# A change to a kernel

A Trainium2 kernel in raw Bass. Each change is traced through the code before it is run; then its result is given, and at the end why.

## The inputs

From the reference program:

~~~python
D_MODEL = 1024
BATCH = 1
SEQ = 256
DEPTH = 2
N_A_LAYERS = DEPTH // 2
N_B_LAYERS = DEPTH - N_A_LAYERS
D_FF = 2816
FFN_HALF = 0.5
EPS = 1e-6
MEM_TOKENS = 256
MEM_HEADS = 4
MEM_HEAD_DIM = 64
MEM_WIDTH = MEM_HEADS * MEM_HEAD_DIM
MIX_WIDTH = D_MODEL - MEM_WIDTH
CONV_CH = MIX_WIDTH
CONV_WIDTH = 3
MLA_HEADS = 6
QK_NOPE_DIM = 128
QK_ROPE_DIM = 64
QK_HEAD_DIM = QK_NOPE_DIM + QK_ROPE_DIM
V_HEAD_DIM = 128
Q_LORA_RANK = 384
KV_LORA_RANK = 256
ROPE_THETA = 10000.0
Q_BLOCK = 128
MEM_LEN = 256
D_RG = 1024
RG_BLOCKS = 4
RG_BLOCK = D_RG // RG_BLOCKS
RG_C = 8.0
CONV_W = 4
D_ML = 1024
ML_HEADS = 4
ML_HEAD_DIM = D_ML // ML_HEADS
ML_CHUNK = 128
D_XA = 1024
XA_HEADS = 4
XA_HEAD_DIM = D_XA // XA_HEADS
N_BRANCH = 3
N_IN = 2 * D_RG + 2 * D_ML + 2 * ML_HEADS + D_XA + N_BRANCH * D_MODEL
D_FF_2 = 3584
N_EXPERTS = 8
TOP_K = 2
MOE_BLOCK = 128
N_DENSE = (DEPTH + 1) // 2
N_MOE = DEPTH // 2
_drawn_inputs = setup_inputs
def setup_inputs(seed=0):
    out = dict(first_inputs(seed))
    for name, value in second_inputs(seed + 1).items():
        if name != "x":
            out[name + "_2"] = value
    return out
def setup_inputs(seed=0):
    import zlib
    import numpy as np
    out = dict(_drawn_inputs(seed))
    spreads = {}
    factors = {'mem_norm_g': 8.0,
     'g_mem_q': 8.0,
     'g_mem_k': 8.0,
     'g_q_lora': 8.0,
     'g_q_nope': 8.0,
     'g_q_rope': 8.0,
     'kv_norm_g': 6.234,
     'g_ckv': 7.4,
     'g_k_nope': 8.0,
     'g_k_rope': 8.0,
     'conv_rg_b_2': 182.032,
     'rg_b_a_2': 200.0,
     'rg_b_x_2': 200.0,
     'conv_ml_b_2': 11.475,
     'ml_b_i_2': 64.0,
     'ml_norm_g_2': 23.34,
     'mem_norm_g_2': 8.0,
     'b_merge_2': 3.699,
     'router_b_2': 39.36,
     'conv_rg_w_2': 22.352,
     'rg_w_a_2': 64.0,
     'rg_w_x_2': 64.0,
     'rg_lambda_2': 64.0,
     'norm_ffn_g_2': 8.0,
     'w_br_rg_2': 8.0}
    for name, (base, spread) in spreads.items():
        noise = np.random.default_rng([zlib.crc32(name.encode()), seed]).standard_normal(out[name].shape)
        drawn = base * np.exp(spread * noise) if base else spread * noise
        out[name] = jnp.asarray(drawn.astype(out[name].dtype))
    for name, factor in factors.items():
        out[name] = (out[name] * factor).astype(out[name].dtype)
    return out
~~~

## The kernel

This version passes the check below. Parts that the changes do not touch are left out, as marked.

~~~python
from contextlib import ExitStack
import numpy as np
import concourse.bass as bass
from concourse import mybir
F32 = mybir.dt.float32
F32R = mybir.dt.float32r
I32 = mybir.dt.int32
ACT = mybir.ActivationFunctionType
ALU = mybir.AluOpType
AXX = mybir.AxisListType.X
PARTS = 128
TOK = 256
TT = TOK // PARTS
D = 1024
KT = D // PARTS
EPS = 1e-6
MEM_HEADS, MEM_HD = 4, 64
MEM_W = MEM_HEADS * MEM_HD
CONV_CH = D - MEM_W
CT = CONV_CH // PARTS
MLA_HEADS, NOPE, ROPE, VHD = 6, 128, 64, 128
Q_LORA, KV_LORA = 384, 256
QLT, KVT = Q_LORA // PARTS, KV_LORA // PARTS
D_FF, D_FF2 = 2816, 3584
HEADS, HD = 4, 256
EXPERTS = 8
SLOTS = 128
CHUNK = 512
NCHUNK = D_FF2 // CHUNK
UNIT = 16 * PARTS
BODY = 6
RING = 3
HALVES = 3
HALF = UNIT // 2
NEG = -1e30
TWO_PI = 2.0 * np.pi
def unit_plan():
    plan = []
    ffn = 3 * (D_FF // 256)
    plan += [("memkv0", 2), ("ffn00", ffn), ("conv_in", 10), ("out0", 4), ("ffn01", ffn)]
    plan += [("dkv", 1), ("kr", 1), ("uk", 1), ("uv", 1), ("memkv1", 2), ("ffn10", ffn),
             ("mla_in", 3), ("uq", 2), ("out1", 4), ("ffn11", ffn)]
    for l in range(2):
        plan += [(f"kv{l}", 8), (f"mu{l}", 4), (f"xq{l}", 4), (f"ax{l}", 4), (f"gx{l}", 4),
                 (f"wq{l}", 1), (f"wk{l}", 1), (f"wv{l}", 1), (f"ay{l}", 4), (f"mo{l}", 4),
                 (f"wa{l}", 1), (f"brx{l}", 4), (f"wx{l}", 1), (f"gr{l}", 4), (f"gm{l}", 4),
                 (f"brr{l}", 4), (f"brm{l}", 4), (f"wo{l}", 4)]
        if l == 0:
            plan += [("ffn2", 3 * (D_FF2 // 256))]
    total = sum(n for _, n in plan)
    plan += [("pad", -total % BODY)]
    start, at = {}, 0
    for name, n in plan:
        start[name] = at
        at += n
    return plan, start, at
PLAN, START, DENSE_UNITS = unit_plan()
def is_split(name):
    return name[:3] == "ffn" or name in ("conv_in", "mla_in") or name[:2] in ("xq", "gx", "ax", "ay", "gr", "mu", "mo", "gm")
def is_parted(name):
    return is_split(name) or name == "kv1" or name[:2] in ("br", "wo")
def layer_order(l):
    runs = [("kv", 0, 8) if l else ("kv", 5, 3), ("mu", 0, 4), ("xq", 0, 4), ("ax", 0, 4), ("gx", 0, 4), ("wv", 0, 1), ("ay", 0, 1),
            ("wq", 0, 1), ("ay", 1, 1), ("wk", 0, 1), ("ay", 2, 1), ("wa", 0, 1), ("ay", 3, 1), ("mo", 0, 4),
            ("brx", 0, 1), ("wx", 0, 1), ("brx", 1, 3), ("gr", 0, 4), ("gm", 0, 4), ("brm", 0, 4), ("brr", 0, 4),
            ("wo", 0, 4)]
    return [(f"{name}{l}", first, n) for name, first, n in runs]
def unit_order():
# ... lines 69 to 82 left out
STREAM, UNIT_OF = [], []
# ... lines 84 to 97 left out
def stretches():
    out, u = [], RING
    while u < ORDERED:
        n = 1
        while u + n < ORDERED and SPLIT[u + n - RING] == SPLIT[u - RING] and STREAM[u + n] == STREAM[u] + n:
# ... lines 103 to 107 left out
def param_plan():
    cols = [("norm_g", 6 * KT), ("mem_norm_g", 2 * KT), ("g_mem_q", 2), ("g_mem_k", 2), ("conv_w", 3 * CT),
# ... lines 110 to 115 left out
    at, out = 0, {}
    for name, n in cols:
        out[name] = (at, n)
        at += n
    return out, at
PARAM, PARAM_COLS = param_plan()
GAINS = 6 * KT
def const_plan():
    cols = [("ident", PARTS), ("ones", 256), ("blocks", PARTS), ("rot", PARTS), ("before", PARTS),
            ("slot", PARTS), ("causal", TT * TOK), ("causal_t", TT * TOK), ("pick", HEADS * TOK),
            ("inv_freq", 1), ("eps", 1), ("lower", EXPERTS * EXPERTS)]
    at, out = 0, {}
    for name, n in cols:
        out[name] = (at, n)
        at += n
    return out, at
CONST, CONST_COLS = const_plan()
def constants():
    c = np.zeros((PARTS, CONST_COLS), np.float32)
    def put(name, a):
        at, n = CONST[name]
        c[:, at:at + n] = a.reshape(PARTS, n)
# ... lines 138 to 143 left out
        if m % 64 < 32:
            rot[m + 32, m] = -1.0
        else:
            rot[m - 32, m] = 1.0
    put("rot", rot)
    put("before", (p[:, None] < p[None, :]).astype(np.float32))
    put("slot", np.broadcast_to(p[None, :].astype(np.float32), (PARTS, PARTS)))
    own = p[:, None] + PARTS * np.arange(TT)[None, :]
    other = np.arange(TOK)
    put("causal", np.where(other[None, None, :] <= own[:, :, None], 0.0, NEG))
    put("causal_t", np.where(other[None, None, :] >= own[:, :, None], 0.0, NEG))
    pick = np.zeros((PARTS, HEADS, TOK), np.float32)
    for h in range(HEADS):
        pick[h, h, :] = 1.0
    put("pick", pick)
    put("inv_freq", (np.float32(10000.0) ** (-np.arange(0, ROPE, 2, dtype=np.float32) / np.float32(ROPE)))[p % 32])
    put("eps", np.full(PARTS, EPS))
    e = np.arange(EXPERTS)
    put("lower", np.broadcast_to((e[None, :] < e[:, None]).astype(np.float32), (PARTS, EXPERTS, EXPERTS)))
    return c
class Tally(dict):
    def add(self, name, n):
        self[name] = self.get(name, 0) + n
        return self[name]
    def now(self, name):
        return self.get(name, 0)
def two_blocks(nc, stream, experts, params, consts, positions, x_in, mem1, mem2, out):
    mem2_in = mem2
    ctx = ExitStack()
    with ctx:
        def sb(name, shape, dt=F32):
            return ctx.enter_context(nc.sbuf_tensor(name, shape, dt))
        def sem(name):
            return ctx.enter_context(nc.semaphore(name))
# ... lines 178 to 185 stand in the diff
        with nc.sbuf_tensor("lent", [PARTS, 2 * RING, KT * (TOK + 3)], F32) as lent:
            pass
        expert_parts = sb("expert_parts", [PARTS, 2 * RING, KT * (TOK + 3)], F32R)
        kept_pages, lent_pages = (0, 1, 2, 3, 6, 7), (4, 5, 9, 10, 11, 8)
        page_of = {i: kept[:, kept_pages.index(i), :] for i in kept_pages}
        page_of.update({i: lent[:, lent_pages.index(i), :] for i in lent_pages})
        par = sb("par", [PARTS, PARAM_COLS])
        con = sb("con", [PARTS, CONST_COLS])
        rs = sb("rs", [PARTS, 6 * TOK])
        sg = sb("sg", [PARTS, 2, 512])
        hid = sb("hid", [PARTS, 2, 512])
        at_s, at_p = hid[:, 0, :], hid[:, 1, :]
        at_t = sb("at_t", [PARTS, 512])
        small = sb("small", [PARTS, 6])
        gate_w = sb("gate_w", [PARTS, 2 * KT, 32 + HEADS])
        small_odd = sb("small_odd", [PARTS, 6])
        q_scale = sb("q_scale", [PARTS, 4 * MLA_HEADS])
        lamt = sb("lamt", [PARTS, 7, 2 * KT])
        rt = sb("rt", [PARTS, 7, 2 * EXPERTS])
        picks = sb("picks", [PARTS, 2 * TT, 2 * EXPERTS + 1])
        mark = sb("mark", [1, 4])
        sq_sum = sb("sq_sum", [PARTS, TOK])
        cnt = sb("cnt", [1, 2], I32)
        bank = [ctx.enter_context(nc.psum_tensor(f"bank{i}", [PARTS, 512], F32)) for i in range(8)]
        def page(i, tiles=KT, width=TOK):
            return page_of[i][:, 0:tiles * width].rearrange("p (k t) -> p k t", k=tiles)
        def padded(i, tiles, pad):
            return page_of[i][:, 0:tiles * (TOK + pad)].rearrange("p (k t) -> p k t", k=tiles)
        def P(name, i=0, n=1):
            at = PARAM[name][0] + i
            return par[:, at:at + n]
        def C(name, i=0, n=None):
            at, size = CONST[name]
            return con[:, at + i:at + i + (size if n is None else n)]
        X, H, SQ = page(0), page(1), page(2)
        ones = C("ones", 0, PARTS)
        flight = ((at_s, at_p, small), (sg[:, 0, :], sg[:, 1, :], small_odd))
        pick = C("pick").rearrange("p (h t) -> p h t", h=HEADS)
        unit_full = [sem(f"unit_full{i}") for i in range(RING)]
        unit_done = sem("unit_done")
# ... lines 226 to 237 left out
        expert_full = [sem(f"expert_full{i}") for i in range(BODY - RING)]
# ... lines 239 to 345 left out
            wait(eng, bank_read[b], p // 3 + 1)
        def ffn_unit(u0, i):
            return u0 if type(i) is int and i == 0 else u0 + 3 * i - 1
        def by_pairs(eng, n, peel, body):
            for i in range(peel):
                body(i, i % 2)
            pairs = (n - peel) // 2
            with eng.Fori(0, pairs) as r:
                for s in range(2):
                    body(2 * r + (peel + s), s)
            for i in range(peel + 2 * pairs, n):
                body(i, i % 2)
        def two(b):
            return b[:, :].rearrange("p (m t) -> p m t", m=2)
        def tokens(i, width):
            return page_of[i][:, 0:TT * width].rearrange("p (m c) -> p m c", m=TT)
        EU0 = ORDERED
        turned_in = (4, 5, 0, 1)
        def MEM_HALF(a, h):
            return a[64 * (h % 2):64 * (h % 2) + 64, h // 2, :]
        mem_raw, mem_n = page(3), (page(5), page(9))
        rs_x, rs_m, rs_xx = rs[:, 4 * TOK:5 * TOK], rs[:, 3 * TOK:4 * TOK], rs[:, 5 * TOK:6 * TOK]
        mem_k, mem_v, mem_q = page(10)[:, 4:6, :], page(10)[:, 6:8, :], page(11)[:, 6:8, :]
        Y_conv, Y_mla = page(5), page(7)
        gate_c, conv_u, conv_y = page(6, CT), padded(7, CT, 2), page(8, CT)
        k_nope, k_rot, k_rope = page(8)[:, 0:6, :], page(8)[:, 6:7, :], page(8)[:, 7:8, :]
        v_mla = tokens(11, MLA_HEADS * VHD)
        angle = page(10)
        sin_t, cos_t = angle[:, 1, :], angle[:, 2, :]
        c_kv, c_q, q_nope = page(7)[:, 0:2, :], page(7)[:, 2:5, :], page(9, MLA_HEADS)
        q_rope, q_rot = page(3)[:, 0:3, :], page(3)[:, 3:6, :]
        rs_flat, sg_flat = rs, sg[:, :, :].rearrange("p a b -> p (a b)")
        mem2 = page(4)
        def part(i):
            return expert_parts[:, lent_pages.index(i), 0:KT * TOK].rearrange("p (k t) -> p k t", k=KT)
        def tiles(hi, lo):
            return [[a[:, k, :] for k in range(KT)] for a in (hi, lo)]
        mem2_hi, mem2_lo = part(9), part(10)
        yx_hi = [a[:, :, :].rearrange("p i (j t) -> p (i j) t", j=2) for a in (hid_hi, hid_lo)]
        yx_parts = ([yx_hi[k // 4][:, k % 4, :] for k in range(KT)], tiles(part(8), part(8))[0])
        ml_parts, rg_parts, merged_parts = tiles(part(4), part(11)), tiles(part(5), part(9)), tiles(part(4), part(10))
        xk, xv, xq, gx = page(5), tokens(6, D), page(8), page(10)
        merged = gx
        ax, ay, gr = padded(9, KT, 3), page(7), page(3)
        mu, mo, gml = padded(7, KT, 3), page(3), page(8)
        rg_c, rg_r, rg_i, rg_a = page(6), page(9), page(5), page(1)
        ml_c, ml_q, ml_k, ml_v = page(3), page(11), page(4), tokens(5, D)
        ml_h = ml_y = ml_q
        rows = page(2)
        x2 = tokens(3, D)
        onehot = page(7, 4, SLOTS)
        scat, gate_slot = half_hi[:, 0, 0:TOK], small[:, 0:1]
        ye_hi, ye_lo = (a[:, :, :].rearrange("p a b -> p (a b)") for a in (hid_hi, hid_lo))
        scat_bank = (2, 4, 5, 6)
        xs_hi, xs_lo = (h_hi[:, 4 * i:4 * i + 4, :].rearrange("p k t -> p (k t)").rearrange("p (k s) -> p k s", k=KT)
                        for i in range(2))
        hT_hi, hT_lo = (h_lo[:, 4 * i:4 * i + 4, :].rearrange("p k t -> p (k t)").rearrange("p (i c) -> p i c", i=2)
                        for i in range(2))
        expert_ring = [ring[:, i, :] for i in range(RING)] + [page_of[i][:, 0:UNIT] for i in (6, 8, 2)]
        w_hi = [expert_parts[:, i, 0:UNIT] for i in range(RING)]
        w_lo = [expert_parts[:, RING, 0:UNIT], expert_parts[:, RING + 1, 0:UNIT],
                half_lo[:, 0:2, :].rearrange("p h c -> p (h c)")]
        @block.sync
        def _(sp):
            def first_unit(s):
                sp.dma_start(ring[:, s, :], stream[STREAM[s], :, :]).then_inc(unit_full[s], 16)
            sp.dma_start(X, x_in).then_inc(x_loaded, 16)
            sp.dma_start(par[:, 0:GAINS], params[:, 0:GAINS]).then_inc(gains_loaded, 16)
            first_unit(0)
            first_unit(1)
            sp.dma_start(con[:], consts).then_inc(loaded, 16)
            first_unit(2)
            sp.dma_start(par[:, GAINS:], params[:, GAINS:]).then_inc(loaded, 16)
            sp.dma_start(mem_raw, mem1).then_inc(mem_in, 16)
            def reload(u, r=0):
                if SPLIT[u - RING]:
                    sp.wait_ge(lo_ready, 2 * BODY * r + 2 * (RANK[u - RING] + 1))
                else:
                    sp.wait_ge(unit_done, BODY * r + (u - RING + 1))
                at = STREAM[u] if type(r) is int else bass.ds(BODY * r + STREAM[u], 1)
                sp.dma_start(ring[:, u % RING, :], stream[at, :, :]).then_inc(unit_full[u % RING], 16)
            for u0, n in stretches():
                loops = n // BODY if n >= 2 * BODY else 0
                if loops:
                    with sp.Fori(0, loops) as r:
                        for s in range(BODY):
                            reload(u0 + s, r)
                for u in range(u0 + BODY * loops, u0 + n):
                    reload(u)
            def expert_in(s, r):
                full = unit_full[s] if s < RING else expert_full[s - RING]
                sp.dma_start(expert_ring[s], experts[s if type(r) is int else bass.ds(BODY * r + s, 1), :, :]).then_inc(full, 16)
            def expert_load(s, r, before=0):
                sp.wait_ge(moe_lo, 2 * BODY * r + 2 * (before + s - BODY + 1))
                expert_in(s, r)
# ... lines 441 to 444 left out
            for s in range(RING):
                sp.wait_ge(lo_ready, 2 * (RANK[EU0 + s - RING] + 1))
# ... lines 447 to 463 left out
        def _(pool):
            pool.dma_start(angle[:, 0, :].bitcast(I32), positions).then_inc(pos_loaded, 16)
            def low(u, r=0):
                for s in range(2):
                    h = 2 * RANK[u] + s
                    pool.wait_ge(hi_ready, 2 * BODY * r + (h + 1))
                    nc.gpsimd.tensor_tensor(half_lo[:, h % HALVES, :], ring[:, u % RING, s * HALF:(s + 1) * HALF],
                                            half_hi[:, h % HALVES, :].bitcast(F32), ALU.subtract).then_inc(lo_ready, 1)
            def lows(u0, n):
                if not SPLIT[u0]:
                    return
                loops = n // BODY if n >= 2 * BODY else 0
                if loops:
                    with pool.Fori(0, loops) as r:
                        for s in range(BODY):
                            low(u0 + s, r)
                for u in range(u0 + BODY * loops, u0 + n):
                    low(u)
            u = 0
            for name, first, n in RUNS:
                lows(u, n)
                u += n
        @block.tensor
        def _(pe):
            t = Tally()
            mm = nc.tensor.matmul
            def unit(u, r=0):
                pe.wait_ge(unit_full[u % RING], 16 * (BODY // RING) * r + 16 * (u // RING + 1))
                return ring[:, u % RING, :]
            def half(u, s, r=0):
                h = 2 * RANK[u] + s
                pe.wait_ge(lo_ready, 2 * BODY * r + (h + 1))
                return half_hi[:, h % HALVES, :], half_lo[:, h % HALVES, :]
            def products(dst, w_hi, w_lo, x_hi, x_lo, start, stop, shared=False):
# ... lines 498 to 503 stand in the diff
                    for k in range(KT):
# ... lines 505 to 512 stand in the diff
                    w_hi, w_lo = half(u, s)
                    if ready:
                        ready(s)
                    for m in range(2):
                        dst = b[:, m * 256:(m + 1) * 256]
                        for i in range(4):
                            k = 4 * s + i
                            start, stop = s == 0 and m == 0 and i == 0, s == 1 and i == 3
                            if token_major:
                                toks, cols = slice(m * PARTS, (m + 1) * PARTS), slice(i * 256, (i + 1) * 256)
                                last = products(dst, x_hi[k][:, toks], x_lo[k][:, toks], w_hi[:, cols], w_lo[:, cols],
                                                start, stop, True)
                            else:
                                cols = slice(i * 256 + m * PARTS, i * 256 + (m + 1) * PARTS)
                                last = products(dst, w_hi[:, cols], w_lo[:, cols], x_hi[k], x_lo[k],
                                                start, stop, True)
                    last.then_inc(first_done if s == 0 else unit_done, 1)
            def column_half(b, u, m):
                w_hi, w_lo = half(u, m)
                for k in range(KT):
                    cols = slice(k * PARTS, (k + 1) * PARTS)
                    last = products(b[:, m * 256:m * 256 + 256], w_hi[:, cols], w_lo[:, cols], h_hi[:, k, :],
                                    h_lo[:, k, :], k == 0, k == KT - 1)
                last.then_inc(first_done if m == 0 else unit_done, 1)
            def opening(first, second=None):
                n = t.add("entry", 1)
                parts = [first + (0,), first + (1,)] + ([second + (0,)] if second else [])
                if n == 1:
                    for i, (b, u, m) in enumerate(parts):
                        h = 2 * RANK[u] + m
                        pe.wait_ge(hi_ready, h + 1)
                        for k in range(KT):
                            if i == 0 and k % 2 == 0:
                                pe.wait_ge(xg_hi, k // 2 + 1)
                            mm(b[:, m * 256:m * 256 + 256], half_hi[:, h % HALVES, k * PARTS:(k + 1) * PARTS], h_hi[:, k, :],
                               start=k == 0 and m == 0, stop=False, skip_group_check=True)
                for i, (b, u, m) in enumerate(parts):
                    w_hi, w_lo = half(u, m)
                    for k in range(KT):
                        if n > 1 and i == 0 and k % 2 == 0:
                            pe.wait_ge(xg_hi, 4 * n - 4 + k // 2 + 1)
                        cols = slice(k * PARTS, (k + 1) * PARTS)
                        dst = b[:, m * 256:m * 256 + 256]
                        if n > 1:
                            mm(dst, w_hi[:, cols], h_hi[:, k, :], start=k == 0 and m == 0, stop=False, skip_group_check=True)
                        mm(dst, w_lo[:, cols], h_hi[:, k, :], start=False, stop=False, skip_group_check=True)
                for i, (b, u, m) in enumerate(parts):
                    w_hi, w_lo = half(u, m)
                    for k in range(KT):
                        if i == 0 and k % 2 == 0:
                            pe.wait_ge(xg_lo, 4 * n - 4 + k // 2 + 1)
                        last = mm(b[:, m * 256:m * 256 + 256], w_hi[:, k * PARTS:(k + 1) * PARTS], h_lo[:, k, :],
# ... lines 565 to 569 left out
            def x_sums():
# ... lines 571 to 573 left out
                for k in range(KT):
                    if k % 2 == 0:
                        pe.wait_ge(sq_ready, t.add("square", 1))
                    last = mm(bank[3][:, 0:TOK], ones, SQ[:, k, :], start=k == 0, stop=k == KT - 1)
# ... lines 578 to 587 left out
            def project(src, units, token_major=False, fresh=False, parts=None, ready=None):
                for u in units:
# ... lines 590 to 599 left out
                    for m in range(2):
                        for k in range(KT):
                            cols = w[:, k * 256:(k + 1) * 256]
                            if token_major:
                                last = mm(b[:, m * 256:m * 256 + 256], src[:, k, m * PARTS:(m + 1) * PARTS], cols,
                                          start=k == 0, stop=k == KT - 1)
                            else:
                                last = mm(b[:, m * 256:m * 256 + 256], cols[:, m * PARTS:(m + 1) * PARTS], src[:, k, :],
                                          start=k == 0, stop=k == KT - 1)
                    last.then_inc(unit_done, 1)
            def norm(nk, gs, mat, sums=bank[3]):
                pe.wait_ge(sq_ready, t.add("square", 1))
                t.add("norm", 1)
                for j in range(0, nk // gs, 2):
                    n = min(2, nk // gs - j)
                    wait(pe, rs_ready, t.now("rs"))
                    for s in range(n):
                        for k in range(gs):
                            last = mm(sums[:, s * 256:s * 256 + 256], mat, SQ[:, (j + s) * gs + k, :],
# ... lines 619 to 621 left out
            def norm_round(j, gs):
# ... lines 623 to 625 left out
                for s in range(2):
                    for k in range(gs):
                        last = mm(bank[3][:, s * 256:s * 256 + 256], ones, SQ[:, (j + s) * gs + k, :],
# ... lines 629 to 636 left out
            def ffn(u0, nf, beside=None):
# ... lines 638 to 642 left out
                def down(i, u, r=0):
                    pe.wait_ge(hid_ready, 2 * r + (h0 + i + 1))
                    for k in range(2):
                        w_hi, w_lo = half(u, k, r)
                        for m in range(KT):
                            cols = slice(m * PARTS, (m + 1) * PARTS)
                            last = products(bank[4 + m // 2][:, (m % 2) * 256:(m % 2) * 256 + 256], w_hi[:, cols], w_lo[:, cols],
# ... lines 650 to 675 left out
            def attention(heads, pieces, value, dv_tiles, dv, between=None, after=None, first=None):
                def scores(h):
# ... lines 678 to 680 left out
                    for q in range(TT):
                        ps = pieces(h)
                        for i, (a, c) in enumerate(ps):
                            last = mm(b[:, q * TOK:(q + 1) * TOK], a[:, q * PARTS:(q + 1) * PARTS], c,
# ... lines 685 to 695 left out
                def values(h):
                    pe.wait_ge(pt_ready, t.now("head"))
                    wait(pe, y_ready, t.now("y"))
                    for j in range(dv_tiles):
                        lo = 64 * (h % 2) if dv == 64 else 0
                        for m in range(TT):
                            last = mm(bank[7][lo:lo + dv, j * TOK:(j + 1) * TOK], value(h, j, m),
# ... lines 703 to 717 left out
            def rope(src, tiles):
                pe.wait_ge(rs_ready, t.now("rs"))
                for i in range(tiles):
                    wait(pe, rope_read, t.now("rope"))
                    mm(bank[3][:, 0:TOK], C("rot"), src[:, i, :], start=True, stop=True).then_inc(rope_done, 1)
                    t.add("rope", 1)
            def quad(src, u, kt, width, tiles):
                w = unit(u)
                wait(pe, quad_read, t.now("quad"))
                for m in range(tiles):
                    for k in range(kt):
                        last = mm(bank[4 + m // 2][:, (m % 2) * TOK:(m % 2 + 1) * TOK],
# ... lines 730 to 762 left out
            for k in range(KT):
                last = mm(bank[p % 3][:, 0:TOK], w[:, k * PARTS:(k + 1) * PARTS], H[:, k, :], start=k == 0, stop=k == KT - 1)
# ... lines 765 to 787 left out
            for m in range(TT):
                for s in range(2):
                    for k in range(KVT):
                        last = mm(bank[4 + 2 * m + s][:, 0:384], c_kv[:, k, m * PARTS:(m + 1) * PARTS],
# ... lines 792 to 802 left out
            for h in range(MLA_HEADS):
                for m in range(TT):
                    mm(bank[3][:, 2 * h + m:2 * h + m + 1], SQ[:, h, m * PARTS:(m + 1) * PARTS], ones[:, 0:1], start=True, stop=True)
            per_tile = bank[3][:, 2 * MLA_HEADS:4 * MLA_HEADS].rearrange("p (i h m) -> p i m h", i=3, m=TT)
            halves = C("blocks").rearrange("p (b c) -> p b c", b=2)[:, :, 0]
            for i, tile in enumerate((SQ[:, 6, :], SQ[:, 7, :], sq_sum[:, :])):
                for m in range(TT):
                    last = mm(per_tile[:, i, m, :], tile[:, m * PARTS:(m + 1) * PARTS], halves, start=True, stop=True)
            last.then_inc(q_summed, 1)
            def scores(h):
# ... lines 813 to 820 left out
                for b, a, c in pieces:
                    for q in range(TT):
                        last = mm(b[:, q * TOK:(q + 1) * TOK], a[:, q * PARTS:(q + 1) * PARTS], c, start=True, stop=True)
# ... lines 824 to 834 left out
            def values(h):
# ... lines 836 to 842 left out
                for m in range(TT):
                    last = mm(bank[7][rows_, 0:TOK], value(m), at_t[:, m * TOK:(m + 1) * TOK], start=m == 0, stop=m == TT - 1)
# ... lines 845 to 850 left out
            for i in range(3):
                last = mm((bank[6][:, 0:TOK], bank[6][:, TOK:2 * TOK], bank[7][:, 0:TOK])[i], C("rot"), q_rope[:, i, :],
# ... lines 853 to 868 left out
            for l in range(2):
# ... lines 870 to 883 left out
                for k in range(KT):
                    last = mm(bank[4][0:32 + HEADS, 0:TOK], gate_w[:, l * KT + k, :], H[:, k, :], start=k == 0, stop=k == KT - 1)
# ... lines 886 to 895 left out
                def block_diagonal(src, u):
                    w = unit(u)
                    pe.wait_ge(quad_read, t.now("quad"))
                    for g in range(4):
                        for m in range(2):
                            for k in range(2):
                                last = mm(bank[4 + g][:, m * TOK:(m + 1) * TOK],
# ... lines 903 to 909 left out
                for m in range(TT):
                    for g in range(4):
                        for k in range(2):
                            last = mm(bank[4 + 2 * m + g // 2][:, (g % 2) * 256:(g % 2 + 1) * 256],
# ... lines 914 to 928 left out
                def ml_scores(h, n):
                    wait(pe, w_ready, n - 1)
                    for s in range(TT):
                        mm(bank[4][:, s * TOK:(s + 1) * TOK], rows[0:32 + HEADS, 0, s * PARTS:(s + 1) * PARTS],
                           rows[0:32 + HEADS, 4 + h, :], start=True, stop=True)
                    for s in range(TT):
                        for k in range(2):
                            last = mm(bank[5][:, s * TOK:(s + 1) * TOK], ml_k[:, 2 * h + k, s * PARTS:(s + 1) * PARTS],
                                      ml_q[:, 2 * h + k, :], start=k == 0, stop=k == 1)
                    last.then_inc(ml_done, 1)
                def ml_sums(h, n):
                    wait(pe, so_ready, n - 1)
                    for j in range(2):
                        for s in range(TT):
                            mm(bank[6][:, j * TOK:(j + 1) * TOK], ml_v[:, s, h * HD + j * PARTS:h * HD + (j + 1) * PARTS],
                               at_t[:, s * TOK:(s + 1) * TOK], start=s == 0, stop=s == TT - 1)
                    for s in range(TT):
                        mm(bank[7][:, 0:TOK], ones, at_t[:, s * TOK:(s + 1) * TOK], start=s == 0, stop=s == TT - 1)
                    mm(bank[7][:, TOK:2 * TOK], pick[0:HEADS, h, 0:PARTS], rows[0:HEADS, 2, :],
# ... lines 948 to 978 left out
            def router(j):
                pe.wait_ge(xg_ready, j + 1)
                for k in (2 * j, 2 * j + 1):
                    for m in range(TT):
                        last = mm(bank[6][:, m * EXPERTS:(m + 1) * EXPERTS], H[:, k, m * PARTS:(m + 1) * PARTS], rw[:, k, :],
# ... lines 984 to 1001 left out
            for c in range(TT):
                total = mm(bank[3][:, c:c + 1], sq_sum[:, c * PARTS:(c + 1) * PARTS], ones[:, 0:1], start=True, stop=True)
# ... lines 1004 to 1009 left out
            mm(bank[7][:, 0:16], C("before"), chosen[:, 0:16], start=True, stop=False, skip_group_check=True)
            mm(bank[7][:, 8:16], ones, chosen[:, 0:8], start=False, stop=True, skip_group_check=True).then_inc(pos_done, 1)
            mm(bank[6][:, 16:32], ones, chosen[:, 0:16], start=True, stop=True).then_inc(pos_done, 1)
            def gather(n, ahead):
# ... lines 1014 to 1017 left out
                for half in range(2):
                    for k in range(4):
                        for m in range(TT):
                            last = mm(bank[2 + half][:, k * SLOTS:(k + 1) * SLOTS],
# ... lines 1022 to 1029 left out
            def scatter(n):
                pe.wait_ge(ye_ready, n + 1)
                for j in range(4):
                    for m in range(2):
                        cols = slice((2 * j + m) * PARTS, (2 * j + m + 1) * PARTS)
                        for i, part in enumerate((ye_hi, ye_lo)):
                            last = mm(bank[scat_bank[j]][:, m * TOK:(m + 1) * TOK], part[:, cols], scat, start=i == 0, stop=i == 1)
# ... lines 1037 to 1042 left out
            with pe.Fori(0, passes) as n:
                def expert_half(u, s, c):
                    pe.wait_ge(moe_lo, 2 * EXPERT_UNITS * n + 24 * c + (2 * u + s + 1))
                    return w_hi[u % RING], w_lo[u % RING]
                def columns(u, b, c=0):
                    for k in range(KT):
                        if k % 2 == 0:
                            hi, lo = expert_half(u + k // 4, k // 2 % 2, c)
                        cols = slice((k % 4) * CHUNK, (k % 4 + 1) * CHUNK)
                        last = products(b[:, :], xs_hi[:, k, :], xs_lo[:, k, :], hi[:, cols], lo[:, cols], k == 0, k == KT - 1)
# ... lines 1053 to 1060 left out
                def down(i, u, c=0):
                    pe.wait_ge(ht_ready, NCHUNK * n + 2 * c + (i + 1))
                    for k in range(4):
                        hi, lo = expert_half(u + k // 2, k % 2, c)
                        rows_k = slice(k * SLOTS, (k + 1) * SLOTS)
                        for s in range(2):
                            cols = slice((k % 2) * D + s * 512, (k % 2) * D + (s + 1) * 512)
                            last = products(bank[5 + s][:, :], hT_hi[:, i % 2, rows_k], hT_lo[:, i % 2, rows_k],
                                            hi[:, cols], lo[:, cols], i == 0 and k == 0, i == NCHUNK - 1 and k == 3)
# ... lines 1070 to 1099 left out
        def _(act):
# ... lines 1101 to 1104 left out
            def roots(nk, gs, dim, dst=rs, at=0, guard=True):
# ... lines 1106 to 1108 left out
                for j in range(0, nk // gs, 2):
                    n = min(2, nk // gs - j)
                    act.wait_ge(ss_ready, t.add("rs", 1))
                    nc.scalar.activation(dst[:, (at + j) * TOK:(at + j + n) * TOK], bank[3][:, 0:n * TOK], ACT.Sqrt,
# ... lines 1113 to 1123 left out
            def hi(u, s, h, r=0):
                act.wait_ge(unit_full[u % RING], 16 * (BODY // RING) * r + 16 * (u // RING + 1))
                nc.scalar.activation(half_hi[:, h % HALVES, :], ring[:, u % RING, s * HALF:(s + 1) * HALF],
# ... lines 1127 to 1131 left out
            def first_half(u):
                act.wait_ge(first_done, RANK[u] + 1)
                feed(2 * RANK[u] + 1, u - 1 + RING)
            def second_half(u, work=None):
# ... lines 1136 to 1138 left out
                feed(2 * RANK[u + 1], u + RING - (not SPLIT[u]))
# ... lines 1140 to 1152 left out
            def x_high(g, j):
                wait(act, x_ready, 4 * t.now("x") - 4 + j + 1)
                for k in (2 * j, 2 * j + 1):
                    last = nc.scalar.activation(h_hi[:, k, :], X[:, k, :], ACT.Copy, scale=g(k))
# ... lines 1157 to 1162 left out
            def opening(g, u0):
# ... lines 1164 to 1167 left out
                feed(2 * RANK[u0], u0 - 1 + RING)
                for j in range(4):
                    x_square(j)
            def opening_by_units(g, u0, units=None):
                for j in range(4):
                    if units:
                        done(units[j])
                    elif j == 3:
                        feed(2 * RANK[u0], u0 - 1 + RING)
# ... lines 1177 to 1306 left out
            def read_out(u, j, dst, func, bias=None):
                b, read = bank[SLOT[u[j]] % 3], bank_read[SLOT[u[j]] % 3]
                def work():
                    if bias is None:
                        last = nc.scalar.activation(dst[:, 2 * j:2 * j + 2, :], two(b), func)
                    else:
                        for s in range(2):
                            last = nc.scalar.activation(dst[:, 2 * j + s, :], b[:, s * TOK:(s + 1) * TOK], func,
# ... lines 1315 to 1348 left out
            for i, dim in ((0, NOPE), (1, ROPE)):
                cols = slice(2 * MLA_HEADS * i, 2 * MLA_HEADS * (i + 1))
                last = nc.scalar.activation(q_scale[:, cols], bank[3][:, cols], ACT.Sqrt, bias=C("eps"), scale=1.0 / dim)
# ... lines 1352 to 1372 left out
            for l in range(2):
# ... lines 1374 to 1390 left out
                nc.scalar.activation(h_hi[:, 0:4, :], H[:, 0:4, :], ACT.Copy).then_inc(h_hi_ready, 1)
                act.wait_ge(normed, t.now("norm"))
                nc.scalar.activation(h_hi[:, 4:8, :], H[:, 4:8, :], ACT.Copy).then_inc(h_hi_ready, 1)
# ... lines 1394 to 1413 left out
                def quads(w_, copy):
# ... lines 1415 to 1417 left out
                    feed(2 * RANK[U[w_][0]], U[w_][0] + RING - 1)
# ... lines 1419 to 1422 left out
                def keys_out(dst, scale):
                    for g in range(4):
                        last = nc.scalar.activation(dst[:, 2 * g:2 * g + 2, :], two(bank[4 + g]), ACT.Copy, scale=scale)
# ... lines 1426 to 1431 left out
                def recurrent(dst, b):
                    for i in range(KT):
                        last = nc.scalar.activation(dst[:, i, :], bank[4 + i // 2][:, (i % 2) * TOK:(i % 2 + 1) * TOK],
# ... lines 1435 to 1499 left out
            def high(u, c=0, n=0):
                loads = (16 * EXPERT_UNITS // BODY) * n + (12 * 16 // BODY) * c + 16 * (u // BODY + 1)
                if u % BODY < RING:
                    act.wait_ge(unit_full[u % BODY], loads + 16 * (EU0 // RING))
                else:
                    act.wait_ge(expert_full[u % BODY - RING], loads)
                if type(n) is int and u < RING:
                    act.wait_ge(unit_done, EU0)
                else:
                    act.wait_ge(unit_done, EXPERT_UNITS * n + 12 * c + (EU0 + u - RING + 1))
                for s in range(2):
                    nc.scalar.activation(w_hi[u % RING][:, s * HALF:(s + 1) * HALF], expert_ring[u % BODY][:, s * HALF:(s + 1) * HALF],
# ... lines 1512 to 1528 left out
            for u in range(RING):
# ... lines 1530 to 1539 left out
            def expert(n, more):
# ... lines 1541 to 1566 left out
                if more:
                    for u in range(RING):
# ... lines 1569 to 1575 left out
        def _(dve):
# ... lines 1577 to 1582 left out
            def tick(s, n=1, at=0):
                v.memset(mark[:, at:at + 1], 0.0).then_inc(s, n)
            def norm(src, nk, gs, g, dst, signal=normed, split=False, r=rs, at=0):
                stats = nk // gs
                dve.wait_ge(rs_ready, t.add("rs", (stats + 1) // 2))
                did(v.reciprocal(r[:, at * TOK:(at + stats) * TOK], r[:, at * TOK:(at + stats) * TOK]))
                for k in range(nk):
                    s = at + k // gs
                    last = v.scalar_tensor_tensor(dst[:, k, :], src[:, k, :], g(k), r[:, s * TOK:(s + 1) * TOK],
# ... lines 1592 to 1596 left out
                if split:
                    n = t.add("split", 1)
                    for i in range(2):
                        dve.wait_ge(h_hi_ready, 2 * n - 1 + i)
                        v.tensor_tensor(h_lo[:, 4 * i:4 * i + 4, :], H[:, 4 * i:4 * i + 4, :],
                                               h_hi[:, 4 * i:4 * i + 4, :].bitcast(F32), ALU.subtract).then_inc(h_split, 1)
            def x_norm(name, i, split=True):
                norm(X, KT, KT, lambda k: P(name, i * KT + k), H, split=split)
            def both(a, n=2):
                return a.unsqueeze(1).broadcast_to([PARTS, n, TOK])
            def x_low(g, j):
                dve.wait_ge(xg_hi, 4 * t.now("entry") + j + 1)
                for k in (2 * j, 2 * j + 1):
                    last = v.scalar_tensor_tensor(h_lo[:, k, :], X[:, k, :], g(k), h_hi[:, k, :].bitcast(F32),
# ... lines 1611 to 1679 left out
            def read_out(u, j, dst, by=None):
                p = SLOT[u[j]]
                dve.wait_ge(unit_done, u[j] + 1)
                if by is None:
                    ins = v.tensor_copy(dst[:, 2 * j:2 * j + 2, :], two(bank[p % 3]))
                else:
                    ins = v.tensor_tensor(dst[:, 2 * j:2 * j + 2, :], two(bank[p % 3]), both(by), ALU.mult)
                ins.then_inc(bank_read[p % 3], 1)
            def add_x(u, g=None, beside=None):
                for j in range(4):
# ... lines 1690 to 1695 left out
                    tick(x_ready, at=j)
# ... lines 1697 to 1703 left out
            def convolve(src, tiles, taps, w, b, dst):
                did(v.memset(src[:, :, 0:taps - 1], 0.0))
                for tap in range(taps):
                    for i in range(tiles):
                        x_ = src[:, i, tap:tap + TOK]
                        if tap == 0 and b is None:
                            ins = v.tensor_scalar(dst[:, i, :], x_, w(tap, i), None, ALU.mult)
                        elif tap == 0:
                            ins = v.tensor_scalar(dst[:, i, :], x_, w(tap, i), b(i), ALU.mult, ALU.add)
                        else:
                            ins = v.scalar_tensor_tensor(dst[:, i, :], x_, w(tap, i), dst[:, i, :], ALU.mult, ALU.add)
# ... lines 1715 to 1756 left out
            def rope(src, tiles, dst):
                dve.wait_ge(sin_ready, 1)
                for i in range(tiles):
                    dve.wait_ge(rope_done, t.add("rope", 1))
                    did(v.tensor_tensor(at_s[:, 0:TOK], bank[3][:, 0:TOK], sin_t, ALU.mult))
                    did(v.tensor_tensor(dst[:, i, :], src[:, i, :], cos_t, ALU.mult))
                    v.tensor_tensor(dst[:, i, :], dst[:, i, :], at_s[:, 0:TOK], ALU.add).then_inc(rope_read, 1)
# ... lines 1764 to 1896 left out
            norm(k_rope, 1, 1, lambda k: P("g_k_rope"), k_rope, at=1)
            norm(mem_q, 2, 1, lambda k: P("g_mem_q", 1), mem_q, at=2)
# ... lines 1899 to 1901 left out
            norm(mem_k, 2, 1, lambda k: P("g_mem_k", 1), mem_k, r=sg_flat, at=1)
# ... lines 1903 to 1909 left out
            for m in range(4):
                dve.wait_ge(q_squared, 4 + m // 2)
                dst, g = (q_nope[:, 5, :], "g_q_nope") if m == 0 else (q_rope[:, m - 1, :], "g_q_rope")
                last = v.tensor_scalar(dst, bank[4 + m // 2][:, (m % 2) * TOK:(m % 2 + 1) * TOK], P(g), None, ALU.mult)
# ... lines 1914 to 1917 left out
            def score(h):
# ... lines 1919 to 1924 left out
                else:
                    i, r = 2 * (h - MEM_HEADS), bank[n % 2]
                    for q in range(TT):
                        cols = slice(q * TOK, (q + 1) * TOK)
                        last = v.scalar_tensor_tensor(raw[:, cols], b[:, cols], q_scale[:, i + q:i + q + 1], C("causal")[:, cols],
                                                      ALU.mult, ALU.add)
                    did(last)
                    for q in range(TT):
                        cols, j = slice(q * TOK, (q + 1) * TOK), 2 * MLA_HEADS + i + q
                        last = v.scalar_tensor_tensor(raw[:, cols], r[:, cols], q_scale[:, j:j + 1], raw[:, cols], ALU.mult, ALU.add)
# ... lines 1935 to 1955 left out
            for i, n, b in ((0, 2, bank[6]), (2, 1, bank[7])):
                dve.wait_ge(rope_done, t.add("rope", 1))
                got, dst = b[:, 0:n * TOK].rearrange("p (i t) -> p i t", i=n), q_rot[:, i:i + n, :]
                swung = at_t[:, 0:n * TOK].rearrange("p (i t) -> p i t", i=n)
                did(v.tensor_tensor(swung, got, both(sin_t, n), ALU.mult))
                did(v.tensor_tensor(dst, q_rope[:, i:i + n, :], both(cos_t, n), ALU.mult))
                v.tensor_tensor(dst, dst, swung, ALU.add).then_inc(rope_read, 1)
# ... lines 1963 to 1973 left out
            for l in range(2):
# ... lines 1975 to 2000 left out
                def gate_rows(h):
# ... lines 2002 to 2009 left out
                    if h == 3:
# ... lines 2011 to 2016 left out
                        v.tensor_tensor(rows[32:32 + HEADS, 4:8, :], row(1).unsqueeze(1).broadcast_to([HEADS, HEADS, TOK]),
# ... lines 2018 to 2133 left out
            others = lg2.unsqueeze(2).broadcast_to([PARTS, TT, EXPERTS, EXPERTS])
            own = lg2.unsqueeze(3).broadcast_to([PARTS, TT, EXPERTS, EXPERTS])
            lower = C("lower").rearrange("p (e f) -> p e f", e=EXPERTS).unsqueeze(1).broadcast_to([PARTS, TT, EXPERTS, EXPERTS])
# ... lines 2137 to 2142 left out
            def low(u, c=0, n=0):
                for s in range(2):
                    dve.wait_ge(moe_hi, 2 * EXPERT_UNITS * n + 24 * c + (2 * u + s + 1))
                    v.tensor_tensor(w_lo[u % RING][:, s * HALF:(s + 1) * HALF], expert_ring[u % BODY][:, s * HALF:(s + 1) * HALF],
                                    w_hi[u % RING][:, s * HALF:(s + 1) * HALF].bitcast(F32), ALU.subtract).then_inc(moe_lo, 1)
# ... lines 2148 to 2176 left out
            def choose(n, ahead):
                at = bass.ds(n + ahead, 1)
                for m in range(TT):
                    v.tensor_scalar(onehot[:, m, :], C("slot"), pm[:, m, at], None, ALU.is_equal)
                    last = v.tensor_scalar(onehot[:, 2 + m, :], C("slot"), pm[:, m, at], gg[:, m, at], ALU.is_equal, ALU.mult)
# ... lines 2182 to 2189 left out
            def taken(n):
                for s in range(2):
                    dve.wait_ge(ye_hi_ready, 2 * n + (s + 1))
                    cols = slice(s * 512, (s + 1) * 512)
                    last = v.scalar_tensor_tensor(ye_lo[:, cols], bank[5 + s][:, :], gate_slot, ye_hi[:, cols].bitcast(F32),
# ... lines 2195 to 2211 left out
            def expert(n, more):
# ... lines 2213 to 2253 left out
                if more:
                    for u in range(RING):
# ... lines 2256 to 2268 left out
def _columns(w):
    k, m = w.shape
    return w.reshape(k // PARTS, PARTS, m // 256, 256).transpose(2, 1, 0, 3).reshape(-1, PARTS, UNIT)
def _halves(w):
    k, m = w.shape
    return w.reshape(KT, PARTS, m // 256, 2, PARTS).transpose(2, 1, 3, 0, 4).reshape(-1, PARTS, UNIT)
def _rows(w):
    f, m = w.shape
    return w.reshape(f // 256, 2, PARTS, m).transpose(0, 2, 1, 3).reshape(-1, PARTS, UNIT)
def _padded(w):
    k, m = w.shape
    a = np.zeros((1, PARTS, UNIT), np.float32)
# ... lines 2281 to 2288 left out
def _blocks(w):
    return w.reshape(4, 2, PARTS, 256).transpose(2, 0, 1, 3).reshape(1, PARTS, UNIT)
def _expert(w1, w3, w2):
    g, u = (w.reshape(2, 4, PARTS, NCHUNK, CHUNK).transpose(3, 0, 2, 1, 4).reshape(NCHUNK, 2, PARTS, UNIT) for w in (w1, w3))
    d = w2.reshape(NCHUNK, 2, 2, PARTS, D).transpose(0, 1, 3, 2, 4).reshape(NCHUNK, 2, PARTS, UNIT)
# ... lines 2294 to 2301 left out
def kernel(**inputs):
# ... lines 2303 to 2339 left out
    stream = np.empty((DENSE_UNITS, PARTS, UNIT), np.float32)
# ... lines 2341 to 2344 left out
    def put(name, x):
        at, n = PARAM[name]
        par[:, at:at + n] = x
# ... lines 2348 to 2359 left out
    at = PARAM["b_if"][0]
    for l in range(2):
        par[:HEADS, at + 2 * l] = a["ml_b_i_2"][l]
        par[:HEADS, at + 2 * l + 1] = a["ml_b_f_2"][l]
    put("router_w", a["router_w_2"][0].reshape(KT, PARTS, EXPERTS).transpose(1, 0, 2).reshape(PARTS, -1))
    put("router_b", np.broadcast_to(a["router_b_2"][0], (PARTS, EXPERTS)))
    arrays = {
        "stream": stream, "experts": experts, "params": par, "consts": constants(),
        "positions": np.ascontiguousarray(np.broadcast_to(a["positions"].astype(np.int32), (PARTS, TOK))),
# ... lines 2369 to 2377 left out
~~~

## The check

Each version is built for the chip and then run in the instruction-level simulator with its race detector on. The run must end, and the outputs must be finite and agree with the reference within bounds. A version can fail by a data race, a semaphore race, a deadlock, NaN or inf, wrong values, a read of memory that it has not written, or a refusal by the build. The simulator fills memory that was never written with NaN and refuses most reads of bytes that still belong to an earlier tile.

## Change 1, to the kernel above

~~~diff
--- before.py
+++ after.py
@@ -178,8 +178,8 @@
         ring = sb("ring", [PARTS, RING, UNIT])
         half_hi = sb("half_hi", [PARTS, HALVES, HALF], F32R)
         half_lo = sb("half_lo", [PARTS, HALVES, HALF], F32R)
-        h_hi = sb("h_hi", [PARTS, KT, TOK], F32R)
-        h_lo = sb("h_lo", [PARTS, KT, TOK], F32R)
+        h_both = sb("h_both", [PARTS, 2, KT, TOK], F32R)
+        h_hi, h_lo = h_both[:, 0, :, :], h_both[:, 1, :, :]
         hid_hi = sb("hid_hi", [PARTS, 2, 512], F32R)
         hid_lo = sb("hid_lo", [PARTS, 2, 512], F32R)
         kept = sb("kept", [PARTS, 6, KT * (TOK + 3)])
@@ -498,6 +498,9 @@
                 mm(dst, w_hi, x_hi, start=start, stop=False, skip_group_check=shared)
                 mm(dst, w_hi, x_lo, start=False, stop=False, skip_group_check=shared)
                 return mm(dst, w_lo, x_hi, start=False, stop=stop, skip_group_check=shared)
+            def doubled(dst, w_hi, w_lo, x_both, start, stop):
+                mm(dst, w_lo, x_both[:, 0, :], start=start, stop=False)
+                return mm(dst.unsqueeze(1).broadcast_to([PARTS, 2, TOK]), w_hi, x_both, start=False, stop=stop)
             def split_columns(b, u, r=0, fresh=False):
                 for m in range(2):
                     w_hi, w_lo = half(u, m, r)
@@ -505,8 +508,8 @@
                         if fresh and m == 0 and k == KT // 2:
                             pe.wait_ge(h_split, 2 * t.now("split"))
                         cols = slice(k * PARTS, (k + 1) * PARTS)
-                        last = products(b[:, m * 256:m * 256 + 256], w_hi[:, cols], w_lo[:, cols], h_hi[:, k, :],
-                                        h_lo[:, k, :], k == 0, k == KT - 1)
+                        last = doubled(b[:, m * 256:m * 256 + 256], w_hi[:, cols], w_lo[:, cols], h_both[:, :, k, :],
+                                       k == 0, k == KT - 1)
                     last.then_inc(first_done if m == 0 else unit_done, 1)
             def parted(b, u, x_hi, x_lo, token_major, ready=None):
                 for s in range(2):
~~~

### Trace

1. Hunks in order.
 - Allocation: `h_hi` and `h_lo`, each `[PARTS, KT, TOK]` F32R, become two views of one tensor `h_both` `[PARTS, 2, KT, TOK]`.
 - New helper `doubled(dst, w_hi, w_lo, x_both, start, stop)`: two matmuls, the second with its destination broadcast over a new dim of 2.
 - `split_columns`: the call to `products` becomes `doubled` with `h_both[:, :, k, :]`. It touches `b[:, m*256:m*256+256]`, a projection bank. Its waits and increments are unchanged.

2. Space. Two tensors of 8*256*4 = 8192 bytes per partition become one of 16384. Growth is zero.

3. Do the views keep their meaning? `h_both[:, 0, :, :]` is `[128, 8, 256]`, contiguous along the partition, with `h_lo` starting 2048 elements later. `h_hi[:, 4 * i:4 * i + 4, :].rearrange("p k t -> p (k t)")` for `xs_hi` merges steps 256 and 1, which remains legal. `.bitcast(F32)` on a slice keeps the element size. The partition dim steps one row of `h_both` (4096 elements), as the Trainium skill's SBUF page requires of dim 0. This closes.

4. Who writes the bytes of `h_both[:, :, k, :]`? Among others, the ACT Copies write `h_hi[:, 0:4, :]` and `h_hi[:, 4:8, :]`. DVE writes `h_lo[:, 4 * i:4 * i + 4, :]` and increments `h_split`. For `fresh`, PE waits at k = 4 with `pe.wait_ge(h_split, 2 * t.now("split"))`. At k = 4 the operand is columns 4*256..5*256 of both halves, covered by that wait. For k = 0..3 the old code read `h_hi[:, k, :]` and `h_lo[:, k, :]` at the same trip, so the set of bytes per trip is the same. For these writes, the wait that opens the first half of `h` is in left-out lines, outside `project`. No read has moved ahead of a wait: within a trip, the first new matmul reads hi with `w_lo`, and `half(u, m, r)` has already waited for `lo_ready`, after which both weight halves exist.

5. Sizes of the second matmul. Moving operand `[128, 2, 256]` has steps 2048 and 1, so 512 columns, within the moving limit. Stationary `w_hi[:, cols]` is 128 by 128. The output has 512 positions but only 256 distinct fp32 words, all in one bank. The counts match: 2*256 on each side. Whether the builder rejects a step of 0 in a PSUM output is not visible in the printed code; the Trainium skill does not say.

6. Accumulation flags. Trip k = 0: `mm(dst, w_lo, x_hi, start=True)` clears the bank's bits and writes 256 columns. The second has `start=False`, so bits are set and it adds. Trips 1 to 7 add. At k = 7 the second has `stop=True`. For m = 1, `start` at k = 0 clears the bits of the finished m = 0 half but not its data, and no later matmul of this unit writes m = 0. This closes as before.

7. What does the second matmul leave in each word? The needed sum is old + w_hi·x_hi + w_hi·x_lo. Column j of the hi block and column 256 + j of the lo block both name word j. The sum is complete only if the second visit reads the word as the first visit left it. The Trainium skill's PSUM page describes accumulation per output element where the bit is set, and streamed columns would visit word j 256 columns apart, which favours the sum.

8. The check is on the simulator's result, however. If one instruction's read-modify-write is done as a block (read all 512 positions, add, store), both visits read the same old value and the later store wins. Then word j ends as old + w_hi·x_lo, and w_hi·x_hi is lost. At k = 0 that leaves only w_lo·x_hi + w_hi·x_lo, and every later k likewise loses its main term. The page speaks of an instruction's output element and does not settle two elements of one instruction on one word, so this is not closed by any printed line.

9. Other places. `last.then_inc(first_done if m == 0 else unit_done, 1)` sits on the second matmul, the last issued; matmuls complete in program order, so readers of the bank see both. Counts of `first_done` and `unit_done` are unchanged: one each per unit. ACT, DVE and PE touch the same bytes of h as before, so no new race appears. All values stay finite in either case, since the lost term is a finite product.

10. Weighing. Layout, waits, semaphores and sizes hold. The riskiest access is the step-0 destination that names each PSUM word twice within one accumulating matmul. If it sums, the version is exact. If the duplicates do not compound, every projection through `split_columns` loses its leading product, with finite and grossly wrong outputs. A build refusal is the smaller alternative. The forecast leans narrowly to wrong values.

Verdict before the run: it gives wrong values (chance of passing: 43 in 100).

### Result

The version was refused by the build.

~~~text
AssertionError: Matmult output 0 (bank2): the access pattern [[512, 128], [0, 2], [1, 256]] ([step, count] pairs, steps in elements) names some elements more than once. No semaphore wait can go between two writes of one instruction, and bass does not define which of them stays (an accumulating DMA loses additions). Name each element once, or split the instruction into several, each waiting for the one before to complete.
  line 666, in ffn: gate_up(1, u0 + 2)
  line 645, in gate_up: split_columns(bank[pair[i % 2][s]], u + s, r)
  line 511, in split_columns: last = doubled(b[:, m * 256:m * 256 + 256], w_hi[:, cols], w_lo[:, cols], h_both[:, :, k, :],
  line 503, in doubled: return mm(dst.unsqueeze(1).broadcast_to([PARTS, 2, TOK]), w_hi, x_both, start=False, stop=stop)
~~~

## Why change 1 failed

Another version passed the same check. Against the failing version (the hunks that bear on the fault; 4 others are left out):

~~~diff
--- before.py
+++ after.py
@@ -498,9 +503,6 @@
                 mm(dst, w_hi, x_hi, start=start, stop=False, skip_group_check=shared)
                 mm(dst, w_hi, x_lo, start=False, stop=False, skip_group_check=shared)
                 return mm(dst, w_lo, x_hi, start=False, stop=stop, skip_group_check=shared)
-            def doubled(dst, w_hi, w_lo, x_both, start, stop):
-                mm(dst, w_lo, x_both[:, 0, :], start=start, stop=False)
-                return mm(dst.unsqueeze(1).broadcast_to([PARTS, 2, TOK]), w_hi, x_both, start=False, stop=stop)
             def split_columns(b, u, r=0, fresh=False):
                 for m in range(2):
                     w_hi, w_lo = half(u, m, r)
@@ -508,8 +510,8 @@
                         if fresh and m == 0 and k == KT // 2:
                             pe.wait_ge(h_split, 2 * t.now("split"))
                         cols = slice(k * PARTS, (k + 1) * PARTS)
-                        last = doubled(b[:, m * 256:m * 256 + 256], w_hi[:, cols], w_lo[:, cols], h_both[:, :, k, :],
-                                       k == 0, k == KT - 1)
+                        last = products(b[:, m * 256:m * 256 + 256], w_hi[:, cols], w_lo[:, cols], h_hi[:, k, :],
+                                        h_lo[:, k, :], k == 0, k == KT - 1)
                     last.then_inc(first_done if m == 0 else unit_done, 1)
             def parted(b, u, x_hi, x_lo, token_major, ready=None):
                 for s in range(2):
~~~

The fault is the second matmul of `doubled`: its destination is `dst.unsqueeze(1).broadcast_to([PARTS, 2, TOK])`. `dst` is `b[:, m * 256:m * 256 + 256]`, so the broadcast adds a dim of step 0 and count 2. The message prints the result for `bank2` as `[[512, 128], [0, 2], [1, 256]]`: 128 partitions, then 2 × 256 = 512 named positions on 256 distinct words, each named twice. The deciding rule comes from the message: each element is named once, since no semaphore wait can go between two writes of one instruction, and bass does not define which write stays. The call chain it prints is `gate_up(1, u0 + 2)`, `split_columns`, `doubled`, `mm`.

The `start` and `stop` flags, the waits and the values have no part in it.

The repair removes `doubled` and returns `split_columns` to `products`, which writes each word once per matmul and adds `w_hi` with `h_lo` as a separate instruction. That cures the cause by restoring three plain matmuls; it does not silence the check.

On a chip. The build refuses this version, so no program exists and nothing reaches a chip.

The trace in hindsight. Step 5 left open the point that decided the run: "Whether the builder rejects a step of 0 in a PSUM output is not visible in the printed code; the Trainium skill does not say." It had the exact facts, 512 positions on 256 words, and then set the legality of the operand aside. Steps 7 and 8 went on to ask what arithmetic a program would do, assuming a program would exist. Whether the two visits sum or one is lost is not run.

The printed line `dst.unsqueeze(1).broadcast_to([PARTS, 2, TOK])` already shows a destination that repeats every element within one instruction. The Trainium skill's DMA page carries the like rule for one DMA: no semaphore wait can go between two writes of one DMA, so each element is named once, while a source may repeat. It is about DMAs, but it shows that a repeated destination is a hazard in itself. Step 10 is false: it called a build refusal "the smaller alternative" and leaned to wrong values, and the build refused. Steps 2 to 4, 6 and 9 stand.

To carry over. When a change puts `broadcast_to` or any step of 0 on the output of a matmul, count the positions against the distinct words first: more positions than words means the build refuses it, before any question of accumulation arises.
